# A change to a kernel

A Trainium2 kernel in raw Bass. Each change is traced through the code before it is run; then its result is given, and at the end why.

## The inputs

From the reference program:

~~~python
D_MODEL = 1024
BATCH = 1
SEQ = 1024
DEPTH = 1
D_MIX = D_MODEL
SSM_WIDTH = D_MIX // 2
SSM_GROUP = 16
SSM_GROUPS = SSM_WIDTH // SSM_GROUP
SSM_STATE = 64
MLA_HEADS = 4
QK_NOPE = 128
QK_ROPE = 64
QK_DIM = QK_NOPE + QK_ROPE
V_HEAD = 128
MLA_WIDTH = MLA_HEADS * V_HEAD
Q_LORA = 256
KV_LORA = 128
PLE_DIM = 256
ROPE_THETA = 10000.0
Q_BLOCK = 128
LN_EPS = 1e-5
RMS_EPS = 1e-6
DT_MIN = 1e-3
DT_MAX = 1e-1
MAX_POS_OFFSET = 4096
DEEPNORM_ALPHA = (2 * DEPTH) ** 0.25
DEEPNORM_BETA = (8 * DEPTH) ** -0.25
IN_SPLITS = (SSM_WIDTH, SSM_WIDTH, Q_LORA, KV_LORA, QK_ROPE, MLA_WIDTH)
D_IN = sum(IN_SPLITS)
IN_SPLIT_POINTS = tuple(int(v) for v in np.cumsum(IN_SPLITS)[:-1])
GRID_W = 64
HEAD_DIM = 64
N_HEADS_DIL = 8
N_HEADS_NA = 8
WIDTH_DIL = N_HEADS_DIL * HEAD_DIM
WIDTH_NA = N_HEADS_NA * HEAD_DIM
DIL_PATTERNS = ((128, 1), (512, 4), (2048, 16))
QUERY_BLOCK = 64
NA_ROWS_MAX = 8
NA_COLS = 16
T5_BUCKETS = 32
T5_MAX_DISTANCE = 1024
D_FF = 2816
CONV_WIDTH = 3
def setup_inputs(seed=0):
    out = dict(first_inputs(seed))
    for name, value in second_inputs(seed + 1).items():
        if name != "x":
            out[name + "_2"] = value
    return out
def setup_inputs(seed=0):
    import zlib
    import numpy as np
    out = dict(_drawn_inputs(seed))
    spreads = {}
    factors = {'a_re': 64.0,
     'a_im': 64.0,
     'log_dt': 64.0,
     'b_re': 64.0,
     'b_im': 64.0,
     'c_re': 64.0,
     'c_im': 64.0,
     'b_glu': 8.0,
     'q_norm_g': 8.0,
     'kv_norm_g': 8.0,
     'g_mix_2': 8.0,
     'g_ffn_2': 3.758,
     'conv_b_2': 8.0,
     'g_final_2': 2.704}
    for name, (base, spread) in spreads.items():
        noise = np.random.default_rng([zlib.crc32(name.encode()), seed]).standard_normal(out[name].shape)
        drawn = base * np.exp(spread * noise) if base else spread * noise
        out[name] = __import__('jax').numpy.asarray(drawn.astype(out[name].dtype))
    for name, factor in factors.items():
        out[name] = (out[name] * factor).astype(out[name].dtype)
    return out
~~~

## The kernel

This version passes the check below. Parts that the changes do not touch are left out, as marked.

~~~python
import math
from contextlib import ExitStack
import numpy as np
import concourse.bass as bass
from concourse import mybir
F32 = mybir.dt.float32
I32 = mybir.dt.int32
F32R = mybir.dt.float32r
ALU = mybir.AluOpType
ACT = mybir.ActivationFunctionType
P = 128
SEQ = 1024
D = 1024
FT = D // P
BANK = 512
# ... lines 16 to 23 left out
STEP = P // GC
# ... lines 25 to 27 left out
HEADS2, HD = 8, 64
N_UP = 22
# ... lines 30 to 43 left out
def program(nc, t, out):
    with ExitStack() as ctx:
        sems = {}
        def S(name):
            if name not in sems:
                sems[name] = ctx.enter_context(nc.semaphore(name))
            return sems[name]
# ... lines 51 to 60 left out
        ps = ctx.enter_context(nc.psum_tensor("ps", [P, 8, BANK], F32))
        def sb(name, cols, dt=F32):
            return ctx.enter_context(nc.sbuf_tensor(f"sb_{name}", [P, cols], dt))
        def page(a, n=1, off=0):
            return cols(a * PAGE + off, (a + n) * PAGE + off)
        def pages(a, n):
            return page(a, n).rearrange("p (k t) -> p k t", k=n)
# ... lines 68 to 71 left out
        ones = sb("ones", P)
        rope_c = sb("rope_c", 2)
        eps = sb("eps", 2)
        csilu = sb("csilu", 8)
        ada = sb("ada", 48)
# ... lines 77 to 82 left out
        ada_raw = sb("ada_raw", 48)
        pick = sb("pick", P)
        def V(name, k):
            a, _ = VEC[name]
            return vec[:, a + k:a + k + 1]
        def VV(name):
            a, n = VEC[name]
            return vec[:, a:a + n]
# ... lines 91 to 119 left out
        X2, X2_SUM = pages(42, FT), page(15)
# ... lines 121 to 127 left out
        DQ, DK, DVT = pages(28, 4), pages(24, 4), pages(38, 4)
        DV = cols(12 * PAGE, 12 * PAGE + 19 * BANK).rearrange("p (s d) -> p s d", s=19)
        DTAB = [32 * PAGE, 12 * PAGE + 19 * BANK]
        DSC = [page(35), page(37), page(38)]
        DPT, DPC = 39 * PAGE, 40 * PAGE
        QN2, ONT = pages(12, 4), pages(16, 4)
# ... lines 134 to 137 left out
        NB = cols(38 * PAGE, 41 * PAGE).rearrange("p (b i v r c) -> p b i v r c", b=2, i=2, v=2, r=16)
        COLM = cols(41 * PAGE, 41 * PAGE + 24)
        VTR = pages(16, 4)
        MRG, GT = pages(20, FT), pages(38, 2)
# ... lines 142 to 148 stand in the diff
        WR_1 = rounded_pages("w_parts_1", 36, 4)
        MH, ML = rounded_pages("mix_high", (15, 46, 48, 49, 42, 43, 44, 45), 8), \
            rounded_pages("mix_low", (16, 17, 18, 19, 24, 25, 26, 27), 8)
# ... lines 152 to 156 left out
        x_spill = nc.dram_tensor("residual", (D, SEQ), F32, kind="Internal").ap()\
            .rearrange("(k p) t -> p k t", p=P)
        relb, gains, zero = sb("relb", 8), sb("gains", 16), sb("zero", 1)
# ... lines 160 to 231 left out
        def attention_dve(dve, A, bufs, items, per_turn, turns, scale, before):
            SBUF, PTB = bufs
            n, step, used = len(items), 0, 0
            for what in steps_of(items, per_turn, turns):
# ... lines 236 to 238 left out
                if isinstance(what, str):
                    _, dst, times = turns[int(what)]
# ... lines 241 to 248 left out
                if i < n:
                    bias, w = items[i][1:3]
# ... lines 251 to 277 left out
        def attention_act(act, A, bufs, items, scale):
            SBUF, PTB = bufs
            n = len(items)
            for i in range(n + LAG):
                if i < n:
# ... lines 283 to 286 left out
                    act.activation(SBUF[i % NSB][:, 0:w], SBUF[i % NSB][:, 0:w], ACT.Exp,
                                   bias=stat[:, 4 + i % 4:5 + i % 4], scale=scale,
# ... lines 289 to 325 left out
        def dl_turned(u, i):
            near = DPT + 512 * (u % 2) + 256 * i
            return two_ranges(near, DPC + 512 * (u % 4) + 256 * i - near)
        def dl_pe(pe):
            for u in range(DL_UNITS + DL_OUT):
                if u < DL_UNITS:
                    hp, b = divmod(u, 8)
                    first = dl_window(b)[0]
# ... lines 334 to 383 left out
        def dl_dve(dve):
            for u in range(DL_UNITS + DL_OUT):
                if u < DL_UNITS:
# ... lines 387 to 392 left out
                    for i in range(2):
                        k = 2 * (u % 4) + i
                        near = dl_window(b)[2]
# ... lines 396 to 410 left out
        def dl_act(act):
            for u in range(DL_UNITS + DL_OUT):
# ... lines 413 to 427 left out
                if o >= 0 and o % 4 == 3:
                    hp, half = divmod(o // 4, 2)
# ... lines 430 to 443 left out
        def na_unit(u):
            hp, m = divmod(u, 8)
            first = max(m - 1, 0)
# ... lines 447 to 515 left out
        def na_act(act):
            for u in range(NA_UNITS + OUT_LAG):
# ... lines 518 to 537 left out
                if o >= 0 and o % 4 == 3:
                    hp, half = divmod(o // 4, 2)
# ... lines 540 to 563 left out
        def tiles_to(N, k):
            names = list(NORMS)
            return sum(NORMS[x] for x in names[:names.index(N)]) + k
        def norms_to(N):
            return list(NORMS).index(N) + 1
        def centred_to(N, k):
            return (FT if N == "ln_1" else 0) + k
        def quarters(x):
            return x.rearrange("p (j t) -> p j t", j=4)
        SPREAD = ps[:, 4:8, 0:256]
        def sum_tiles(pe, bank, ones_, x, start, stop):
            for j in range(4):
                mm = pe.matmul(ps[32 * j:32 * j + 32, bank, 0:256], ones_[:, 0:32], x[:, 256 * j:256 * j + 256],
                               start=start, stop=stop)
            return mm
# ... lines 579 to 582 left out
            return mm
        def norm_pe(pe, N, kts, src, ones_, centered, T, ready=None, parts=FT):
            if centered:
                for k in range(parts):
# ... lines 587 to 593 stand in the diff
                sum_tiles(pe, 2, ones_, T[k % 2], k == 0, k == kts - 1).then_inc(S("norm_square_used"), 1)
# ... lines 595 to 604 stand in the diff
            if k == 0:
                return
            dve.wait_ge(S("norm_square"), tiles_to(N, k + 1))
            if k >= 2:
# ... lines 609 to 655 stand in the diff
        BLOCKS_WIN = 32
        B_UKV, B_UQ, B_GLU, B_PP = 32, 33, 35, 37
        B_WOUT = 39
# ... lines 659 to 665 left out
        B_UP = B_WOUT2 + 8
        B_DOWN = B_UP + 2 * N_UP
# ... lines 668 to 670 left out
        def nth(b):
            return KINDS[:b - B_WOUT].count(KINDS[b - B_WOUT])
        @block.sync
        def _(sp):
            def load(b, q, src, cols=PAGE):
                sp.dma_start(ring[:, b % RING, 0:cols], src).then_inc(S(f"w_landed{b % RING}"), 16)
            def loads(base, first, srcs):
                for j, (src, cols) in enumerate(srcs):
                    if not (isinstance(first, int) and first + j < RING):
                        sp.wait_ge(S("w_used"), first + (j - RING + 1))
# ... lines 681 to 738 left out
            for hp in range(4):
                if hp >= 2:
                    sp.wait_ge(S("na_scores_read"), 16 * (hp - 1))
                for i in range(2):
                    for r in range(16):
                        first = min(max(r - 4, 0), 8)
                        src = bass.AP(t["rpb"].tensor, (15 * (2 * hp + i) + r - first) * P + 48, [[1, 8], [P, 8], [1, 24]])
# ... lines 746 to 755 left out
                sp.wait_ge(S("norm_ready"), tiles_to("final", k + 1))
# ... lines 757 to 805 left out
            pool.wait_ge(S("norm_ready"), tiles_to("q_norm", 2))
# ... lines 807 to 874 left out
        def _(act):
# ... lines 876 to 897 left out
            def z(tile, dst, func):
                act.wait_ge(S("z_tile"), tile + 1)
                src = two(2 * (tile % 2))
                if tile < 4:
                    dst = dst.rearrange("p (s n) -> p n s", s=STEP)
                    src = src.rearrange("p (n s) -> p n s", s=STEP)
                act.activation(dst, src, func).then_inc(S("z_free"), 1)
            def ada_read(a0, n):
# ... lines 906 to 955 left out
            for m in range(4):
                act.wait_ge(S("q_tile"), m + 1)
                act.activation(QN[:, m, :], two(2 * (m % 2)), ACT.Copy).then_inc(S("q_free"), 1)
# ... lines 959 to 969 left out
            for m in range(8):
                act.wait_ge(S("pp_tile"), m + 1)
                act.activation(PP[:, m, :], two(2 * (m % 2)), ACT.Copy).then_inc(S("pp_free"), 1)
                if m % 2:
                    act.activation(MH[4 + m // 2], GM[:, m // 2, :], ACT.Copy).then_inc(S("gm_high"), 1)
            for m in range(8):
                act.wait_ge(S("u_ready"), m + 1)
                act.activation(UH[m], XN[:, m, :], ACT.Copy).then_inc(S("u_high"), 1)
            ada_read(16, 8)
            for m in range(8):
# ... lines 980 to 1009 stand in the diff
                    src = two(2 * (m % 2))
                    if m < 4 and A == "na":
                        act.activation(QN2[:, m, :].rearrange("p (m r c) -> p m r c", m=8, c=8), by_tile(src),
                                       ACT.Copy, scale=HD ** -0.5).then_inc(S("na_qk_free"), 1)
                    elif m < 4:
                        act.activation(DQ[:, m, :].rearrange("p (b r j) -> p b r j", b=8, r=4),
                                       src.rearrange("p (b j r) -> p b r j", b=8, r=4),
                                       ACT.Copy, scale=HD ** -0.5).then_inc(S("dil_qk_free"), 1)
                    else:
                        keys = K2 if A == "na" else DK
                        act.activation(keys[:, m - 4, :], src, ACT.Copy).then_inc(S(f"{A}_qk_free"), 1)
                ada_read(a0, 8)
# ... lines 1022 to 1027 stand in the diff
                act.wait_ge(S("na_v_tiles"), j + 1)
                act.activation(VTR[:, j, :].rearrange("p (m r c) -> p m r c", m=8, c=8), by_tile(two(2 * j)), ACT.Copy)\
                    .then_inc(S("na_v_act"), 1)
            qk_tiles("na", 40)
            na_act(act)
            act.wait_ge(S("na_out_read"), 8)
            for k in range(FT):
                act.activation(BH[k], OAT[:, k, :] if k < 4 else ONT[:, k - 4, :], ACT.Copy).then_inc(S("h_high"), 1)
            def merge_body(i):
                for j in range(4):
                    for half in range(2):
                        act.wait_ge(S("gate_tile"), i * 8 + (2 * j + half + 1))
                        if not (isinstance(i, int) and i == 0 and j < 1):
                            act.wait_ge(S("gate_used"), i * 4 + j)
                        act.activation(GT[:, half, :], two(2 * half), ACT.Sigmoid)\
# ... lines 1043 to 1047 left out
            act.dma_start(X3, x_spill).then_inc(S("x2_back"), 16)
            for k in range(FT):
                high(k, "gate_used", k + 1, MRG)
            act.wait_ge(S("gains_made"), 2)
            for k in range(FT):
# ... lines 1053 to 1061 stand in the diff
                        act.wait_ge(S("up_tile"), i * 4 + (2 * j + half + 1))
                        if not (isinstance(i, int) and i == 0):
                            act.wait_ge(S("ffn_ready"), i * 2 + (j - 1))
                        n = i * 2 + j
                        act.activation(UPB[:, 2 * j + half, :], two(4 * j + 2 * half), ACT.Identity,
                                       scale=one(conv, n + (2 + half) * N_UP),
                                       bias=one(conv, n + (6 + half) * N_UP)).then_inc(S("up_centre"), 1)
# ... lines 1069 to 1074 left out
            act.wait_ge(S("up_tile"), 2 * N_UP)
            act.dma_start(X4, x_spill).then_inc(S("x3_back"), 16)
            act.wait_ge(S("ffn_ready"), N_UP)
            for kk in range(2 * N_UP):
                if N_UP + 3 <= kk < N_UP + 7:
                    act.wait_ge(S("x4_ready"), kk - N_UP - 2)
                    square_act(act, "final", kk - N_UP - 3, lambda k: X4[:, k, :], TEMPS_4)
                if kk >= 2:
                    act.wait_ge(S("down_used"), kk - 1)
                act.activation(AR[kk % 2], ACTV[:, kk % N_UP, :], ACT.Copy).then_inc(S("ffn_high"), 1)
# ... lines 1085 to 1092 stand in the diff
            def link(ins):
                chain[0] += 1
                ins.then_inc(S("dve_chain"), 1)
                dve.wait_ge(S("dve_chain"), chain[0])
            def tt(o, a, b, op):
                link(dve.tensor_tensor(o, a, b, op))
            def reduce_angle(a, n):
                link(dve.tensor_scalar(n, a, 1.0 / _TWO_PI, ROUND, ALU.mult, ALU.add))
                link(dve.tensor_scalar(n, n, ROUND, None, ALU.subtract))
                for part in (TP1, TP2, TP3):
                    link(dve.scalar_tensor_tensor(a, n, -part, a, ALU.mult, ALU.add))
                link(dve.tensor_scalar(a, a, PI_IN, -PI_IN, ALU.min, ALU.max))
# ... lines 1105 to 1260 left out
            dve.wait_ge(S("norm_ready"), tiles_to("q_norm", 2))
# ... lines 1262 to 1279 left out
            for m in range(4):
# ... lines 1281 to 1285 left out
                dve.sem_inc(S("glu_used"), 1)
            dve.wait_ge(S("cm_landed"), 16)
            attention_dve(dve, "mla", BUFS_1, *mla_items(), MLA_SCALE, lambda i: None)
            for k in range(4):
                dve.wait_ge(S("gm_high"), k + 1)
                dve.tensor_tensor(ML[4 + k], GM[:, k, :], MH[4 + k].bitcast(F32), ALU.subtract).then_inc(S("gm_split"), 1)
            for m in range(8):
                dve.wait_ge(S("wo_tile"), m + 1)
                dve.scalar_tensor_tensor(XN[:, m, :], XN[:, m, :], ALPHA, two(2 * (m % 2)),
                                         ALU.mult, ALU.add).then_inc(S("u_ready"), 1)
            for k in range(8):
                dve.wait_ge(S("u_high"), k + 1)
                dve.tensor_tensor(UL[k], XN[:, k, :], UH[k].bitcast(F32), ALU.subtract).then_inc(S("u_split"), 1)
            for i in range(2):
                for j in range(4):
                    m = 4 * i + j
                    dve.wait_ge(S("pg_free"), m + 1)
                    tt(X2[:, m, :], X2[:, m, :], PP[:, m, :], ALU.mult)
                    dve.tensor_tensor(X2[:, m, :], XN[:, m, :], X2[:, m, :], ALU.add)\
                        .then_inc(S("ple_ready"), 1)
                    dve.wait_ge(S("ple_ready"), m + 1)
                    if m:
                        if m > 1:
# ... lines 1309 to 1328 stand in the diff
            for s in range(19):
                dve.wait_ge(S("dil_v_turned"), s + 1)
                dve.tensor_copy(DV[:, s, :], ps[:, 5 + s % 3, :]).then_inc(S("dil_v_ready"), 1)
# ... lines 1332 to 1340 left out
            dve.wait_ge(S("ada_read"), 5)
            tt(ada[:, 32:48], ada_raw[:, 32:48], VV("b_ada")[:, 32:48], ALU.add)
            link(dve.scalar_tensor_tensor(gains[:, 8:16], ada[:, 32:40], 1.0, VV("g_ffn"), ALU.add, ALU.mult))
            dve.sem_inc(S("gains_made"), 1)
            for k in range(FT):
                dve.wait_ge(S("h_high"), FT + k + 1)
                dve.tensor_tensor(BL[k], OAT[:, k, :] if k < 4 else ONT[:, k - 4, :], BH[k].bitcast(F32),
                                  ALU.subtract).then_inc(S("h_split"), 1)
            def merge_body(i):
                for j in range(4):
# ... lines 1351 to 1356 left out
                    dve.tensor_tensor(pg(MRG, i * 4 + j), a, b, ALU.add).then_inc(S("gate_used"), 1)
# ... lines 1358 to 1360 left out
            low(2 * FT, lambda k: MRG[:, k, :])
            dve.wait_ge(S("x2_back"), 16)
            for m in range(FT):
# ... lines 1364 to 1373 stand in the diff
                    n = i * 2 + j
                    for half in range(2):
                        y, src = UPB[:, 2 * j + half, :], two(4 * j + 2 * half)
                        dve.wait_ge(S("up_centre"), i * 4 + (2 * j + half + 1))
                        dve.scalar_tensor_tensor(y[:, 1:], src[:, :SEQ - 1],
                                                 one(conv, n + (half * N_UP)), y[:, 1:],
                                                 ALU.mult, ALU.add).then_inc(S("up_left"), 1)
                        dve.wait_ge(S("up_left"), i * 4 + (2 * j + half + 1))
                        dve.scalar_tensor_tensor(y[:, :SEQ - 1], src[:, 1:],
                                                 one(conv, n + ((4 + half) * N_UP)), y[:, :SEQ - 1],
                                                 ALU.mult, ALU.add).then_inc(S("up_taps"), 1)
# ... lines 1385 to 1388 left out
            for kk in range(2 * N_UP + 1):
                if kk in (N_UP + 1, 2 * N_UP):
# ... lines 1391 to 1393 left out
                    for j in range(4):
                        x = X4[:, 4 * g + j, :]
                        dve.scalar_tensor_tensor(x, two(2 * j), ada[:, 40 + 4 * g + j:41 + 4 * g + j], x,
                                                 ALU.mult, ALU.add).then_inc(S("x4_ready"), 1)
                if N_UP + 4 <= kk < N_UP + 8:
                    square_dve(dve, "final", kk - N_UP - 4, TEMPS_4)
                if kk < 2 * N_UP:
# ... lines 1401 to 1409 stand in the diff
                pe.wait_ge(S(f"w_landed{b % RING}"), 16 * (b // RING + 1) if q is None else q * 16 + 16)
            def tile(bank, slot, rhs, kts=FT, at=0, start=True, stop=True, k0=0, step=P, give_back=False, ready=None,
                     between=None):
                for k in range(kts):
                    if ready:
                        ready(k)
                    if between and k == kts // 2:
                        between()
                    for nt in range(2):
                        mm = pe.matmul(ps[:, bank + nt, :], ring[:, slot, at + k * step:at + k * step + P],
                                       rhs(k0 + k)[:, nt * BANK:(nt + 1) * BANK],
                                       start=start and k == 0, stop=stop and k == kts - 1)
                        if give_back and k == 0 and nt == 0:
                            mm.then_inc(S("w_used"), 1)
                return mm
            def ada_column(a, back):
                pe.wait_ge(S("ada_summed"), a + 1)
                a0, n = [x for x in ADA_STAGES if x[0] <= a][-1]
                if a == a0 and a > 0:
                    pe.wait_ge(S("ada_read"), ADA_STAGES.index((a0, n)))
# ... lines 1430 to 1439 left out
            def products(bank, w_high, w_low, high, low, give_back=None, ready=None, low_ready=None, between=None):
                late = low_ready is not None
# ... lines 1442 to 1460 left out
            def tile3(bank, slot, give_back=None, waits=None, between=None):
                ready = None if waits is None else lambda k: pe.wait_ge(S("h_split"), waits + k + 1)
                return products(bank, WR[slot], WR[2 + slot], HH, HL, give_back, ready, None, between)
            def with_ada(tiles, base, a0, done, free, rhs, ready=None):
                for m in range(*tiles):
# ... lines 1466 to 1469 left out
                    tile(2 * (m % 2), b % RING, rhs, ready=ready if m == 0 else None, give_back=m > 0,
                         between=(lambda: ada_column(a0 + m - 1, "w_used")) if m else None).then_inc(S(done), 1)
# ... lines 1472 to 1477 left out
                     lambda k: pe.wait_ge(S("norm_ready"), tiles_to("ln_emb", k + 1)))
# ... lines 1479 to 1529 left out
            pe.wait_ge(S("norm_scaled"), tiles_to("kv_norm", 1))
            norm_pe(pe, "q_norm", 2, None, ones_q[:], False, TEMPS_2)
            pe.wait_ge(S("norm_ready"), tiles_to("kv_norm", 1))
# ... lines 1533 to 1546 left out
            pe.sem_inc(S("w_used"), 1)
            pe.wait_ge(S("norm_ready"), tiles_to("q_norm", 2))
# ... lines 1549 to 1556 left out
            pe.sem_inc(S("w_used"), 1)
# ... lines 1558 to 1566 left out
            pe.sem_inc(S("w_used"), 1)
# ... lines 1568 to 1578 left out
                    pe.sem_inc(S("w_used"), 1)
# ... lines 1580 to 1584 left out
            for m in range(8):
# ... lines 1586 to 1591 left out
                if m % 4 == 3:
                    pe.wait_ge(S("pp_tile"), m + 1)
                    pe.sem_inc(S("w_used"), 1)
            def mixed(k):
                pe.wait_ge(S("gs_split" if k < 4 else "gm_split"), k % 4 + 1)
            def split_with_ada(base, a0, done, free, before, high, low, ready, low_ready=None):
                for m in range(8):
                    n = nth(base + 2 * m)
                    pe.wait_ge(S("w_split"), n + 1)
# ... lines 1601 to 1604 left out
                    products(2 * (m % 2), WR_1[n % 2], WR_1[2 + n % 2], high, low, "w_used" if m else None,
                             None if m else ready, None if m else low_ready,
                             (lambda: ada_column(a0 + m - 1, "raw_used")) if m else None).then_inc(S(done), 1)
                ada_last(a0 + 7, "raw_used", "w_used")
            split_with_ada(B_WOUT, 16, "wo_tile", "u_ready", "pp_free", MH, ML, mixed)
            split_with_ada(B_WPG, 24, "pg_tile", "pg_free", "u_ready", UH, UL, lambda k: pe.wait_ge(S("u_high"), k + 1),
                           lambda k: pe.wait_ge(S("u_split"), k + 1))
# ... lines 1612 to 1626 stand in the diff
                else:
                    bank = 5 + s % 3
                    if s < 8:
                        src = lambda j: DVT[:, j, :].rearrange("p (i x r) -> p r i x", i=2, r=4)[:, s // 2, s % 2, :]
                    else:
                        first = P * (s - 7) - 64 if s < 15 else (0, 1, 6, 7)[s - 15] * P
                        src = lambda j: DVT[:, j, first:first + P]
                for j in range(4):
                    mm = pe.transpose(ps[:, bank, j * P:(j + 1) * P], src(j), ident[:])
                mm.then_inc(S(f"{A}_v_turned"), 1)
            def qk_tiles(A, base, a0):
                sets, banks = (8, 2) if A == "na" else (19, 3)
                for m in range(8):
                    n = nth(base + 2 * m)
                    pe.wait_ge(S("w_split"), n + 1)
# ... lines 1642 to 1645 left out
                    tile3(2 * (m % 2), n % 2, "w_used" if m else None,
                          between=(lambda: ada_column(a0 + m - 1, "raw_used")) if m else None)\
# ... lines 1648 to 1676 left out
                pe.sem_inc(S("w_used"), 1)
# ... lines 1678 to 1691 left out
            for m in range(8):
# ... lines 1693 to 1697 left out
                    tile3(2 * half, n % 2, "w_used" if m or half else None).then_inc(S("gate_tile"), 1)
# ... lines 1699 to 1702 left out
                for k in range(FT):
                    if m == 0:
                        pe.wait_ge(S("h_split"), FT + k + 1)
                    for q, (w_, x_) in enumerate(((0, BH), (0, BL), (2, BH))):
                        for nt in range(2):
# ... lines 1708 to 1710 left out
                            if k == 0 and q == 0 and nt == 0:
                                mm.then_inc(S("w_used"), 1)
                mm.then_inc(S("branch_tile"), 1)
            pe.wait_ge(S("branch_tile"), 8)
            pe.sem_inc(S("w_used"), 1)
            pe.wait_ge(S("gate_free"), 16)
            pe.wait_ge(S("gate_used"), 8)
            def wo2_body(i):
                first = isinstance(i, int) and i == 0
                for j in range(4):
                    n = nth(B_WOUT2 + j)
                    pe.wait_ge(S("w_split"), i * 4 + (n + 1))
                    if not (first and j < 2):
                        pe.wait_ge(S("x3_ready"), i * 4 + (j - 1))
                    start = first and j == 0
                    tile3(2 * (j % 2), n % 2, None if start else "w_used", 2 * FT if start else None)\
                        .then_inc(S("wo2_tile"), 1)
            wo2_body(0)
            with pe.Fori(1, 2) as i:
                wo2_body(i)
# ... lines 1731 to 1748 stand in the diff
            pe.wait_ge(S("up_tile"), 2 * N_UP)
            pe.sem_inc(S("w_used"), 1)
            pe.wait_ge(S("ffn_ready"), N_UP)
            for kk in range(2 * N_UP):
                g, k = divmod(kk, N_UP)
                n = nth(B_DOWN + kk // 2)
                pe.wait_ge(S("w_split"), n + 1)
                pe.wait_ge(S("ffn_split"), kk + 1)
                for m in range(4):
                    if k == 0 and g == 1:
                        pe.wait_ge(S("x4_ready"), m + 1)
# ... lines 1760 to 1767 left out
def kernel(**inputs):
# ... lines 1769 to 1826 left out
    onehot = _np.zeros((33, 2048), _np.float32)
    onehot[bucket, _np.arange(2048)] = 1.0
    onehot[32] = _np.where(times > 0, _np.log(_np.maximum(times, 1)), MASKED)
# ... lines 1830 to 1857 left out
~~~

## The check

Each version is built for the chip and then run in the instruction-level simulator with its race detector on. The run must end, and the outputs must be finite and agree with the reference within bounds. A version can fail by a data race, a semaphore race, a deadlock, NaN or inf, wrong values, a read of memory that it has not written, or a refusal by the build. The simulator fills memory that was never written with NaN and refuses most reads of bytes that still belong to an earlier tile.

## Change 1, to the kernel above

~~~diff
--- before.py
+++ after.py
@@ -142,7 +142,7 @@
         ACTV, UPB = pages(12, N_UP), pages(38, 4)
         TEMPS_4 = (page(42), page(43), page(44))
         TEMPS_5 = (page(28), page(29), page(30))
-        HV, HV2 = pages(24, FT), pages(20, FT)
+        HV, HV2, H4 = pages(24, FT), pages(20, FT), pages(16, 4)
         X3, X4 = pages(12, FT), pages(4, FT)
         HH, HL = rounded_pages("h_high", 4, FT), rounded_pages("h_low", 42, FT)
         WR = rounded_pages("w_parts", 34, 4)
@@ -587,7 +587,7 @@
                     ready(k)
                     mm = sum_tiles(pe, 0, ones_, src(k), k == 0, k == parts - 1)
                 mm.then_inc(S("norm_mean"), 1)
-                pe.wait_ge(S("norm_mean_read"), centred_to(N, FT) // FT)
+                pe.wait_ge(S("norm_stat_read"), centred_to(N, FT) // FT)
                 spread_tiles(pe, T[2][:, 0:256]).then_inc(S("norm_mean_spread"), 1)
             for k in range(kts):
                 pe.wait_ge(S("norm_square"), tiles_to(N, k + 1))
@@ -595,10 +595,15 @@
             pe.wait_ge(S("norm_rstd"), norms_to(N))
             spread_tiles(pe, T[2][:, 256:512]).then_inc(S("norm_spread"), 1)
         SUMMED = ("rms_ffn", "final")
+        ADDED = {"rms_ffn": 7, "final": 4}
         def added_to(N, k):
-            return (FT - 1) * (1 + SUMMED.index(N)) + max(k, 1)
+            return FT - 1 + (ADDED["rms_ffn"] - 1) * SUMMED.index(N) + max(k, 1)
+        def summed_to(N, k):
+            return tiles_to("rms_ffn", 0) + SUMMED.index(N) + k - ADDED[N] + 1
         def square_act(act, N, k, src, T):
-            if k >= 2:
+            if k - 2 >= ADDED[N]:
+                act.wait_ge(S("norm_square_used"), summed_to(N, k - 2))
+            elif k >= 2:
                 act.wait_ge(S("tile_added"), added_to(N, k - 2))
             act.activation(T[k % 2], src(k), ACT.Square).then_inc(S("norm_square"), 1)
         def square_dve(dve, N, k, T):
@@ -609,47 +614,57 @@
                 dve.wait_ge(S("tile_added"), added_to(N, k - 1))
             dve.tensor_tensor(T[2], T[0] if k == 1 else T[2], T[k % 2], ALU.add).then_inc(S("tile_added"), 1)
         def sum_pe(pe, N, T):
-            pe.wait_ge(S("tile_added"), added_to(N, FT - 1))
-            sum_tiles(pe, 2, ones[:], T[2], True, True).then_inc(S("norm_square_used"), 1)
+            pe.wait_ge(S("tile_added"), added_to(N, ADDED[N] - 1))
+            if N == "final":
+                pe.wait_ge(S("x4_ready"), 5)
+            sum_tiles(pe, 0, ones[:], T[2], True, False)
+            for k in range(ADDED[N], FT):
+                pe.wait_ge(S("norm_square"), tiles_to(N, k + 1))
+                sum_tiles(pe, 0, ones[:], T[k % 2], False, k == FT - 1).then_inc(S("norm_square_used"), 1)
             pe.wait_ge(S("norm_rstd"), norms_to(N))
             spread_tiles(pe, T[2][:, 256:512]).then_inc(S("norm_spread"), 1)
-        def norm_act(act, N, kts, src, dst, gain, bias, epscol, centered, T, then=None):
-            if N in SUMMED:
-                act.wait_ge(S("norm_square_used"), tiles_to(SUMMED[0], SUMMED.index(N) + 1))
-            else:
-                for k in range(kts):
-                    if centered:
-                        act.wait_ge(S("norm_centred"), centred_to(N, k + 1))
-                    if k >= 2:
-                        act.wait_ge(S("norm_square_used"), tiles_to(N, k - 1))
-                    act.activation(T[k % 2], src(k), ACT.Square).then_inc(S("norm_square"), 1)
-                act.wait_ge(S("norm_square_used"), tiles_to(N, kts))
+        def root_act(act, N, T, epscol):
+            act.wait_ge(S("norm_square_used"), summed_to(N, FT - 1))
+            act.activation(T[2][:, 256:512], ps[:, 0, 0:256], ACT.Sqrt, bias=eps[:, epscol:epscol + 1])\
+                .then_inc(S("norm_std"), 1)
+        def squares_act(act, N, kts, src, epscol, centered, T):
+            for k in range(kts):
+                if centered:
+                    act.wait_ge(S("norm_centred"), centred_to(N, k + 1))
+                if k >= 2:
+                    act.wait_ge(S("norm_square_used"), tiles_to(N, k - 1))
+                act.activation(T[k % 2], src(k), ACT.Square).then_inc(S("norm_square"), 1)
+            act.wait_ge(S("norm_square_used"), tiles_to(N, kts))
             act.activation(T[2][:, 256:512], ps[:, 2, 0:256], ACT.Sqrt, bias=eps[:, epscol:epscol + 1])\
                 .then_inc(S("norm_std"), 1)
+        def norm_act(act, N, kts, src, dst, gain, bias, epscol, centered, T):
+            squares_act(act, N, kts, src, epscol, centered, T)
             for k in range(kts):
                 act.wait_ge(S("norm_scaled"), tiles_to(N, k + 1))
-                if then and k > 0:
-                    then(k - 1)
                 if bias is None:
                     act.activation(dst(k), dst(k), ACT.Copy, scale=gain(k)).then_inc(S("norm_ready"), 1)
                 else:
                     act.activation(dst(k), dst(k), ACT.Identity, scale=gain(k), bias=bias(k))\
                         .then_inc(S("norm_ready"), 1)
-            if then:
-                then(kts - 1)
         def norm_dve(dve, N, kts, src, dst, centered, T):
+            rstd_dve(dve, N, kts, src, centered, T)
+            for k in range(kts):
+                dve.tensor_tensor(quarters(dst(k)), quarters(src(k)), SPREAD, ALU.mult).then_inc(S("norm_scaled"), 1)
+        def rstd_dve(dve, N, kts, src, centered, T, between=None):
             if centered:
                 dve.wait_ge(S("norm_mean"), centred_to(N, FT) // FT)
-                dve.tensor_copy(T[2][:, 0:256], ps[:, 0, 0:256]).then_inc(S("norm_mean_read"), 1)
+                dve.tensor_copy(T[2][:, 0:256], ps[:, 0, 0:256]).then_inc(S("norm_stat_read"), 1)
                 dve.wait_ge(S("norm_mean_spread"), centred_to(N, FT) // FT)
                 for k in range(kts):
                     dve.tensor_tensor(quarters(src(k)), quarters(src(k)), SPREAD, ALU.subtract)\
                         .then_inc(S("norm_centred"), 1)
+            if between:
+                between()
             dve.wait_ge(S("norm_std"), norms_to(N))
             dve.reciprocal(T[2][:, 256:512], T[2][:, 256:512]).then_inc(S("norm_rstd"), 1)
             dve.wait_ge(S("norm_spread"), norms_to(N))
-            for k in range(kts):
-                dve.tensor_tensor(quarters(dst(k)), quarters(src(k)), SPREAD, ALU.mult).then_inc(S("norm_scaled"), 1)
+        def y_ready(k):
+            return tiles_to("ln_1", 0) + max(2 * k, 1)
         TEMPS_1 = (page(24), page(25), page(26))
         TEMPS_2 = (page(44), page(45), page(46))
         TEMPS_3 = (page(12), page(13), page(14))
@@ -980,30 +995,40 @@
                 act.wait_ge(S("pg_tile"), m + 1)
                 act.activation(X2[:, m, :], two(2 * (m % 2)), ACT.Sigmoid).then_inc(S("pg_free"), 1)
             ada_read(24, 8)
-            norm_act(act, "ln_1", FT, lambda k: X2[:, k, :], lambda k: X2[:, k, :],
-                     lambda k: V("ln_g", k), lambda k: V("ln_b", k), 0, True, TEMPS_3)
+            squares_act(act, "ln_1", FT, lambda k: X2[:, k, :], 0, True, TEMPS_3)
             def high(k, ready, count, src):
                 act.wait_ge(S(ready), count)
                 act.activation(HH[k], src[:, k, :], ACT.Copy).then_inc(S("h_high"), 1)
-            act.wait_ge(S("gains_made"), 1)
-            act.wait_ge(S("norm_ready"), tiles_to("ln_1", FT))
-            act.dma_start(x_spill, X2).then_inc(S("x2_spilled"), 16)
-            norm_act(act, "rms_mix", FT, lambda k: X2[:, k, :], lambda k: HV[:, k, :],
-                     lambda k: gains[:, k:k + 1], lambda k: ada[:, k:k + 1], 1, False, TEMPS_3,
-                     lambda k: high(k, "norm_ready", tiles_to("rms_mix", k + 1), HV))
             act.wait_ge(S("pool_step"), POOL_STEP["dist_masked"])
             act.wait_ge(S("dist_tile"), 1)
-            far = ps[0:HEADS2, 4:8, :].rearrange("p b (x f) -> p b x f", f=4)[:, :, :, 3]
-            near = page(22)[0:HEADS2, 0:512]
-            every4 = page(22)[0:HEADS2, 512:1024]
-            act.activation(near[:, 191:256], ps[0:HEADS2, 5, 447:512], ACT.Copy).then_inc(S("dist_free"), 1)
-            act.activation(near[:, 256:320], ps[0:HEADS2, 6, 0:64], ACT.Copy).then_inc(S("dist_free"), 1)
-            act.activation(every4.rearrange("p (b x) -> p b x", b=4)[:, 0], far[:, 0], ACT.Copy).then_inc(S("dist_free"), 1)
-            act.activation(every4[:, 128:239], far[:, 1, 0:111], ACT.Copy).then_inc(S("dist_free"), 1)
-            act.activation(every4[:, 272:384], far[:, 2, 16:128], ACT.Copy).then_inc(S("dist_free"), 1)
-            act.activation(every4[:, 384:512], far[:, 3], ACT.Copy).then_inc(S("dist_free"), 1)
-            act.wait_ge(S("dist_free"), 6)
+            near, every4 = page(22)[0:HEADS2, 0:512], page(22)[0:HEADS2, 512:1024]
+            act.activation(near[:, 191:320], ps[0:HEADS2, 1, 0:129], ACT.Copy).then_inc(S("dist_free"), 1)
+            act.activation(every4[:, 0:239], ps[0:HEADS2, 3, 0:239], ACT.Copy).then_inc(S("dist_free"), 1)
+            act.activation(every4[:, 272:512], ps[0:HEADS2, 3, 272:512], ACT.Copy).then_inc(S("dist_free"), 1)
+            act.wait_ge(S("dist_free"), 3)
             act.dma_start(dist_dram, page(22)[0:HEADS2, :]).then_inc(S("dist_in_dram"), 16)
+            for k in range(FT):
+                act.wait_ge(S("norm_scaled"), tiles_to("ln_1", k + 1))
+                if k >= 2:
+                    act.wait_ge(S("norm_square_used"), tiles_to("rms_mix", k - 1))
+                act.activation(TEMPS_3[k % 2], X2[:, k, :], ACT.Square, bias=V("ln_b", k)).then_inc(S("norm_square"), 1)
+            def biased(k):
+                act.activation(HV[:, k, :], X2[:, k, :], ACT.Identity, bias=V("ln_b", k)).then_inc(S("norm_ready"), 1)
+            biased(0)
+            act.wait_ge(S("norm_square_used"), tiles_to("rms_mix", FT))
+            act.activation(TEMPS_3[2][:, 256:512], ps[:, 2, 0:256], ACT.Sqrt, bias=eps[:, 1:2]).then_inc(S("norm_std"), 1)
+            act.wait_ge(S("gains_made"), 1)
+            for k in range(FT):
+                if k + 1 < FT:
+                    biased(k + 1)
+                act.wait_ge(S("norm_scaled"), tiles_to("rms_mix", k + 1))
+                act.activation(HH[k], X2[:, k, :], ACT.Identity, scale=gains[:, k:k + 1], bias=ada[:, k:k + 1])\
+                    .then_inc(S("norm_ready"), 1)
+                if k >= 4:
+                    act.wait_ge(S("h_split"), k - 3)
+                act.activation(H4[:, k % 4, :], X2[:, k, :], ACT.Identity, scale=gains[:, k:k + 1], bias=ada[:, k:k + 1])\
+                    .then_inc(S("h_high"), 1)
+            act.dma_start(x_spill, HV).then_inc(S("x2_spilled"), 16)
             def qk_tiles(A, a0):
                 for m in range(8):
                     act.wait_ge(S(f"{A}_qk_tile"), m + 1)
@@ -1022,6 +1047,7 @@
             for j in range(2):
                 act.wait_ge(S("dil_v_tiles"), j + 1)
                 act.activation(DVT[:, j, :], two(2 * j), ACT.Copy).then_inc(S("dil_v_act"), 1)
+            act.wait_ge(S("x2_spilled"), 16)
             qk_tiles("dil", 32)
             dl_act(act)
             for j in range(2):
@@ -1053,9 +1079,14 @@
                 act.wait_ge(S("x3_ready"), k + 1)
                 square_act(act, "rms_ffn", k, lambda k: X3[:, k, :], TEMPS_5)
             act.dma_start(x_spill, X3).then_inc(S("x3_spilled"), 16)
-            norm_act(act, "rms_ffn", FT, lambda k: X3[:, k, :], lambda k: HV2[:, k, :],
-                     lambda k: gains[:, 8 + k:9 + k], lambda k: ada[:, 24 + k:25 + k], 1, False, TEMPS_5,
-                     lambda k: high(k, "norm_ready", tiles_to("rms_ffn", k + 1), HV2))
+            root_act(act, "rms_ffn", TEMPS_5, 1)
+            for k in range(FT):
+                act.wait_ge(S("norm_scaled"), tiles_to("rms_ffn", k + 1))
+                act.activation(HH[k], HV2[:, k, :], ACT.Identity, scale=gains[:, 8 + k:9 + k], bias=ada[:, 24 + k:25 + k])\
+                    .then_inc(S("h_high"), 1)
+            for k in range(FT):
+                act.activation(HV2[:, k, :], HV2[:, k, :], ACT.Identity, scale=gains[:, 8 + k:9 + k],
+                               bias=ada[:, 24 + k:25 + k]).then_inc(S("norm_ready"), 1)
             def up_body(i):
                 for j in range(2):
                     for half in range(2):
@@ -1085,8 +1116,7 @@
             for k in range(4, FT):
                 act.wait_ge(S("x4_ready"), k + 1)
                 square_act(act, "final", k, lambda k: X4[:, k, :], TEMPS_4)
-            norm_act(act, "final", FT, lambda k: X4[:, k, :], lambda k: X4[:, k, :],
-                     lambda k: V("g_final", k), None, 1, False, TEMPS_4)
+            root_act(act, "final", TEMPS_4, 1)
         @block.vector
         def _(dve):
             chain = [0]
@@ -1309,20 +1339,34 @@
                             dve.wait_ge(S("tile_added"), m - 1)
                         dve.tensor_tensor(X2_SUM, X2_SUM if m > 1 else X2[:, 0, :], X2[:, m, :], ALU.add)\
                             .then_inc(S("tile_added"), 1)
-            norm_dve(dve, "ln_1", FT, lambda k: X2[:, k, :], lambda k: X2[:, k, :], True, TEMPS_3)
-            dve.wait_ge(S("ada_read"), 3)
-            tt(ada[:, 0:32], ada_raw[:, 0:32], VV("b_ada")[:, 0:32], ALU.add)
-            link(dve.scalar_tensor_tensor(gains[:, 0:8], ada[:, 8:16], 1.0, VV("g_mix"), ALU.add, ALU.mult))
-            dve.sem_inc(S("gains_made"), 1)
-            norm_dve(dve, "rms_mix", FT, lambda k: X2[:, k, :], lambda k: HV[:, k, :], False, TEMPS_3)
-            def low(base, src):
+            def modulation_1():
+                dve.wait_ge(S("ada_read"), 3)
+                tt(ada[:, 0:32], ada_raw[:, 0:32], VV("b_ada")[:, 0:32], ALU.add)
+                link(dve.scalar_tensor_tensor(gains[:, 0:8], ada[:, 8:16], 1.0, VV("g_mix"), ALU.add, ALU.mult))
+                dve.sem_inc(S("gains_made"), 1)
+            rstd_dve(dve, "ln_1", FT, lambda k: X2[:, k, :], True, TEMPS_3, modulation_1)
+            for k in range(FT):
+                x = quarters(X2[:, k, :])
+                dve.scalar_tensor_tensor(x, x, V("ln_g", k), SPREAD, ALU.mult, ALU.mult).then_inc(S("norm_scaled"), 1)
+            rstd_dve(dve, "rms_mix", FT, None, False, TEMPS_3)
+            dve.tensor_copy(quarters(page(15)), SPREAD).then_inc(S("norm_stat_read"), 1)
+            dve.wait_ge(S("norm_stat_read"), 3)
+            def low_mix(k):
+                dve.wait_ge(S("h_high"), k + 1)
+                dve.tensor_tensor(HL[k], H4[:, k % 4, :], HH[k].bitcast(F32), ALU.subtract).then_inc(S("h_split"), 1)
+            for k in range(FT):
+                dve.wait_ge(S("norm_ready"), y_ready(k))
+                dve.tensor_tensor(X2[:, k, :], HV[:, k, :], page(15), ALU.mult).then_inc(S("norm_scaled"), 1)
+                if k:
+                    low_mix(k - 1)
+            low_mix(FT - 1)
+            def low(base, src, ready=None):
                 for k in range(FT):
+                    if ready:
+                        ready(k)
                     dve.wait_ge(S("h_high"), base + k + 1)
                     dve.tensor_tensor(HL[k], src(k), HH[k].bitcast(F32), ALU.subtract)\
                         .then_inc(S("h_split"), 1)
-            dve.wait_ge(S("x2_spilled"), 16)
-            dve.wait_ge(S("norm_scaled"), tiles_to("rms_mix", FT))
-            low(0, lambda k: HV[:, k, :])
             for j in range(2, 4):
                 dve.wait_ge(S("dil_v_tiles"), j + 1)
                 dve.tensor_copy(DVT[:, j, :], two(2 * j)).then_inc(S("dil_v_dve"), 1)
@@ -1364,10 +1408,11 @@
                 dve.wait_ge(S("wo2_tile"), m + 1)
                 dve.scalar_tensor_tensor(X3[:, m, :], two(2 * (m % 2)), ada[:, 16 + m:17 + m], X3[:, m, :],
                                          ALU.mult, ALU.add).then_inc(S("x3_ready"), 1)
-                square_dve(dve, "rms_ffn", m, TEMPS_5)
+                if m < ADDED["rms_ffn"]:
+                    square_dve(dve, "rms_ffn", m, TEMPS_5)
             dve.wait_ge(S("x3_ready"), 8)
             norm_dve(dve, "rms_ffn", FT, lambda k: X3[:, k, :], lambda k: HV2[:, k, :], False, TEMPS_5)
-            low(3 * FT, lambda k: HV2[:, k, :])
+            low(3 * FT, lambda k: HV2[:, k, :], lambda k: dve.wait_ge(S("norm_ready"), tiles_to("rms_ffn", k + 1)))
             dve.wait_ge(S("x3_spilled"), 16)
             with dve.Fori(0, N_UP // 2) as i:
                 for j in range(2):
@@ -1401,9 +1446,10 @@
                     dve.wait_ge(S("ffn_high"), kk + 1)
                     dve.tensor_tensor(AR[2 + kk % 2], ACTV[:, kk % N_UP, :],
                                       AR[kk % 2].bitcast(F32), ALU.subtract).then_inc(S("ffn_split"), 1)
-            for k in range(4, FT):
-                square_dve(dve, "final", k, TEMPS_4)
-            norm_dve(dve, "final", FT, lambda k: X4[:, k, :], lambda k: X4[:, k, :], False, TEMPS_4)
+            rstd_dve(dve, "final", FT, None, False, TEMPS_4)
+            for k in range(FT):
+                x = quarters(X4[:, k, :])
+                dve.scalar_tensor_tensor(x, x, V("g_final", k), SPREAD, ALU.mult, ALU.mult).then_inc(S("norm_ready"), 1)
         @block.tensor
         def _(pe):
             def block_landed(b, q=None):
@@ -1612,15 +1658,15 @@
             pe.wait_ge(S("ada_read"), 3)
             norm_pe(pe, "ln_1", FT, lambda k: X2_SUM, ones[:], True, TEMPS_3,
                     lambda k: pe.wait_ge(S("tile_added"), FT - 1), 1)
-            norm_pe(pe, "rms_mix", FT, None, ones[:], False, TEMPS_3)
-            pe.wait_ge(S("norm_scaled"), tiles_to("rms_mix", FT))
             pe.wait_ge(S("relb_landed"), 16)
             pe.wait_ge(S("onehot_landed"), 16)
-            for x in range(4):
-                mm = pe.matmul(ps[0:HEADS2, 4 + x, :], relb[0:33, :], page(20, 2)[0:33, x * BANK:(x + 1) * BANK],
-                               start=True, stop=True)
-            mm.then_inc(S("dist_tile"), 1)
-            pe.wait_ge(S("dist_free"), 6)
+            onehot = page(20, 2)[0:33, :]
+            pe.matmul(ps[0:HEADS2, 1, 0:129], relb[0:33, :], onehot[:, 959:1088], start=True, stop=True)
+            pe.matmul(ps[0:HEADS2, 3, :], relb[0:33, :], onehot.rearrange("p (x f) -> p f x", f=4)[:, 3, :],
+                      start=True, stop=True).then_inc(S("dist_tile"), 1)
+            norm_pe(pe, "rms_mix", FT, None, ones[:], False, TEMPS_3)
+            pe.wait_ge(S("dist_free"), 3)
+            pe.wait_ge(S("norm_stat_read"), 3)
             def values_turned(A, s):
                 if A == "na":
                     src, bank = lambda j: VTR[:, j, s * P:(s + 1) * P], 5 + s % 2
@@ -1731,18 +1777,34 @@
             pe.wait_ge(S("wo2_tile"), 8)
             pe.sem_inc(S("w_used"), 1)
             sum_pe(pe, "rms_ffn", TEMPS_5)
-            pe.wait_ge(S("norm_scaled"), tiles_to("rms_ffn", FT))
+            def up_first():
+                for late in (False, True):
+                    for m in range(2):
+                        n = nth(B_UP + m)
+                        pe.wait_ge(S("w_split"), n + 1)
+                        for k in range(FT):
+                            pe.wait_ge(S("h_split" if late else "h_high"), 3 * FT + k + 1)
+                            for w_ in (0,) if late else (0, 2):
+                                for nt in range(2):
+                                    mm = pe.matmul(ps[:, 2 * m + nt, :], WR[n % 2 + w_][:, k * P:(k + 1) * P],
+                                                   (HL if late else HH)[k][:, nt * BANK:(nt + 1) * BANK],
+                                                   start=not late and k == 0 and w_ == 0, stop=late and k == FT - 1)
+                                    if late and m and k == 0 and nt == 0:
+                                        mm.then_inc(S("w_used"), 1)
+                        if late:
+                            mm.then_inc(S("up_tile"), 1)
+                pe.wait_ge(S("norm_scaled"), tiles_to("rms_ffn", FT))
             def up_body(i):
                 first = isinstance(i, int) and i == 0
-                for j in range(2):
+                if first:
+                    up_first()
+                for j in range(1 if first else 0, 2):
                     for half in range(2):
                         n = nth(B_UP + 2 * j + half)
                         pe.wait_ge(S("w_split"), i * 4 + (n + 1))
                         if not first:
                             pe.wait_ge(S("up_taps"), i * 4 + (2 * j + half - 3))
-                        start = first and j == 0 and half == 0
-                        tile3(4 * j + 2 * half, n % 2, None if start else "w_used", 3 * FT if start else None)\
-                            .then_inc(S("up_tile"), 1)
+                        tile3(4 * j + 2 * half, n % 2, "w_used").then_inc(S("up_tile"), 1)
             up_body(0)
             with pe.Fori(1, N_UP // 2) as i:
                 up_body(i)
~~~

### Trace

1. Hunks in order.
- New `H4 = pages(16, 4)`.
- `norm_mean_read` becomes `norm_stat_read`.
- `ADDED`, `added_to`, `summed_to`, `square_act` and `sum_pe` are recounted. The two summed norms move from PSUM bank 2 to bank 0.
- `norm_act` and `norm_dve` are split into `squares_act`, `root_act` and `rstd_dve`. `y_ready` is new.
- ACT ln_1/rms_mix: distance table through banks 1 and 3, HV holds the biased y, HH and H4 are made from X2, and HV is spilled.
- ACT waits `x2_spilled` before `qk_tiles("dil")`.
- rms_ffn: HH is written first, HV2 afterwards. In final, ACT does only the squares and the root.
- DVE: ln_g folded in, SPREAD copied to page 15, `low_mix`, and `norm_ready` for final.
- PE: distance matmuls before rms_mix, and `up_first`.

2. Does `norm_stat_read` count correctly? The copy in `rstd_dve` gives 1 for ln_emb and 2 for ln_1, matching `centred_to(N, FT) // FT`: 8//8 and 16//8. The page 15 copy gives 3. DVE and PE both wait for 3, and only DVE increments it.

3. Distance table. The old near parts were bank 5 columns 447..511, global 959..1023, and bank 6 columns 0..63, global 1024..1087. The new `onehot[:, 959:1088]` is the same 129 columns, placed at 191:320. The old `far` was element 4x+3; the new rearrange picks `[:, 3, :]`, 512 values. Pieces 0:128 plus 111 give 0:239; block 2 from 16 gives 272; the end is 512. Each output fits one bank (129 and 512 fp32), with 33 contraction rows. Three ACT reads increment `dist_free` to 3, and both waits ask for 3.

4. Do banks 1 and 3 collide? The last pg tile used banks 2 and 3, and its sigmoid precedes the ln_1 squares on ACT. PE reaches the distance matmuls only after ln_1's `norm_rstd`. DVE then reads banks 4 to 7, and ACT has finished bank 2's root. During rms_mix PE writes bank 2 while ACT reads 1 or 3. Separate banks.

5. Deadlock around the distance step? ACT waits `dist_tile` before the rms_mix squares; PE issues it right after ln_1's spread, needing `relb_landed` and `onehot_landed`. Whether those loads, or pool's `dist_masked`, wait on an rms_mix count is in left-out lines. Nothing printed makes such a cycle.

6. The `norm_ready` sequence relative to ln_1's base: y0=1, y1=2, HH0=3, y2=4, HH1=5, y3=6, up to y7=14, HH6=15, HH7=16. `max(2 * k, 1)` gives 1, 2, 4, ..., 14, exactly the y indices. The total of 16 equals two norms of 8, so later counts hold. Before DVE overwrites X2[k] it has y_k complete, and all squares precede `norm_std`.

7. Progress of that pipeline. k=0: ACT issues y1, then waits scaled 1, which needs only y0. DVE's scaled 2 needs y1, then `low_mix(0)` needs h_high 1. k=4: ACT needs h_split 1, given after scaled 2. k=7: h_split 4, given after scaled 5. No cycle.

8. HL[k] shares page 42+k with X2[k]. `low_mix` waits h_high k+1, attached to the H4 activation, the second and last X2[k] reader after the HH activation. The Trainium skill, "ScalarE/VectorE/GpSimdE queues are strict FIFO" in PSUM — Partial Sum Buffer, supports HH preceding H4. The slot H4[k%4] is rewritten only after h_split k-3, the reader of tile k-4. H4's former contents, `UL` on 16..19, were consumed by PE in the pg tiles, whose `pg_tile` ACT has waited for.

9. Is HV complete when `act.dma_start(x_spill, HV)` is issued, with no `norm_ready` wait before it? ACT has waited scaled rms_mix 8, whose DVE instruction waited y_7. So all eight tiles are landed transitively. Pages 24..31 are next written by DK and DQ, after ACT's `x2_spilled` 16. The spilled value is y with gain and bias, as before.

10. Arithmetic: X2 = (x-mean)·g·rstd. Square with bias `ln_b` gives y². HV = X2+b, then HV times page 15, then gain and shift. Page 15 is laid out by `quarters`, the same column order as SPREAD. Its old data, X2_SUM, was read by PE before `norm_mean`. `scalar_tensor_tensor(x, x, V(..), SPREAD)` has one PSUM tensor input, which is legal.

11. PE no longer waits rms_mix `norm_scaled`. Banks 4-7 are released by `norm_stat_read` 3, banks 1 and 3 by `dist_free` 3, and bank 2 by the root before `norm_rstd`. HH/HL are guarded by `h_split` in the first tile's ready wait, assuming the unseen V caller passes it as before.

12. rms_ffn sums. DVE adds k=1..6: `tile_added` goes from 7 to 13, and `added_to("rms_ffn", 6)` = 13. PE then writes bank 0; tile m=6 in banks 0,1 was read before `square_dve(6)`, while m=7 uses 2,3. The k=7 square adds with start False per quadrant. `summed_to(rms_ffn, 7)` = base+1, one increment. ACT at k=7 rewrites T[1] after add 5. Clean.

13. final sums. Adds go to 16, and `added_to("final", 3)` = 7+6+3 = 16. Increments for k=4..7 are base+2..base+5, as `summed_to` gives. ACT k=5 waits add 3; k=6 waits base+2; k=7 base+3. Bank 0 is guarded by `x4_ready` 5, tile 4's read. T[2] is overwritten by the root only after base+5, so PE is done reading it.

14. `norm_ready` for final now comes from DVE, earlier ones from ACT. Can the two mix? DVE waited `norm_ready` through rms_ffn 8 in `low`, so ACT's increments had all landed. `norm_scaled` for final disappears, and no printed wait needs it.

15. `up_first`. Early pass: m=0 in banks 0,1 and m=1 in banks 2,3, w_ 0 and 2 times HH. The late pass adds WR high times HL. Start occurs once per bank, and open groups lie in different banks. Bank 0's root read precedes `norm_std`; tile 7's read of banks 2,3 precedes scaled 1. `h_high` is 24+k+1 after three groups of 8. Both weight parities are available from the initial `w_used`, as the old tile 1 waited its split before giving one back. Late m=1 gives back block 0 after its last read; the next tile gives back block 1. Banks 4-7 wait for `norm_scaled`.

16. HV2 in place on ACT: it is rewritten after the HH reads in program order, with no wait on those reads. `low` waits both the matching `norm_ready` and h_high. ACTV's overlap with HV2 and X3 follows `low` and `x3_spilled`.

17. Weighing. No fault was found on the printed lines. The riskiest new access is HL[k] over X2[k] with H4 recycled, closed by `dve.wait_ge(S("h_high"), k + 1)` and `act.wait_ge(S("h_split"), k - 3)`. What remains open is the unseen sync and pool gating of the earlier distance step. The forecast is that it passes.

Verdict before the run: it passes the check (chance of passing: 82 in 100).

### Result

The version passed the check. It also gave the right result on a Trainium2 chip.

## Why change 1 passed

A near version failed with a data race:

~~~text
PsumBankConflict: PSUM bank conflict (core 0): PE WRITE(ps) and the earlier DVE READ(ps) both use PSUM bank 2, partitions 0-31, and nothing orders them: the earlier instruction is DVE instruction #1062 and engine PE is only synchronized with DVE instructions through #1061.
[cut]
~~~

From that version to this one:

~~~diff
--- before.py
+++ after.py
@@ -616,13 +616,15 @@
         def sum_pe(pe, N, T):
             pe.wait_ge(S("tile_added"), added_to(N, ADDED[N] - 1))
-            sum_tiles(pe, 2, ones[:], T[2], True, False)
+            if N == "final":
+                pe.wait_ge(S("x4_ready"), 5)
+            sum_tiles(pe, 0, ones[:], T[2], True, False)
             for k in range(ADDED[N], FT):
                 pe.wait_ge(S("norm_square"), tiles_to(N, k + 1))
-                sum_tiles(pe, 2, ones[:], T[k % 2], False, k == FT - 1).then_inc(S("norm_square_used"), 1)
+                sum_tiles(pe, 0, ones[:], T[k % 2], False, k == FT - 1).then_inc(S("norm_square_used"), 1)
             pe.wait_ge(S("norm_rstd"), norms_to(N))
             spread_tiles(pe, T[2][:, 256:512]).then_inc(S("norm_spread"), 1)
         def root_act(act, N, T, epscol):
             act.wait_ge(S("norm_square_used"), summed_to(N, FT - 1))
-            act.activation(T[2][:, 256:512], ps[:, 2, 0:256], ACT.Sqrt, bias=eps[:, epscol:epscol + 1])\
+            act.activation(T[2][:, 256:512], ps[:, 0, 0:256], ACT.Sqrt, bias=eps[:, epscol:epscol + 1])\
                 .then_inc(S("norm_std"), 1)
         def squares_act(act, N, kts, src, epscol, centered, T):
~~~

The easiest place to break is `sum_pe`. The kernel before the change started its sum after the eighth tile's add, which DVE issues after its PSUM reads, so bank 2 was already free. With `ADDED` the rms_ffn sum starts at `tile_added` 7 + 6 = 13, the add for m=6. DVE may then still be reading `two(2 * (m % 2))` for m=7, which is banks 2 and 3.

The near version summed into bank 2. Its message says PE is synchronized through DVE #1061 while DVE #1062 reads bank 2. Those are likely the m=6 add and the m=7 `scalar_tensor_tensor`; the message names neither.

This version sums into bank 0. For rms_ffn the last DVE reader of bank 0 is m=6, issued before that add, and the add also waits for a square that follows `x3_ready` 7. For final, `tile_added` 16 comes before the second group's reads, so `pe.wait_ge(S("x4_ready"), 5)` waits for tile 4, that group's reader of banks 0 and 1. ACT's root reads bank 0 too, and PE waits `norm_rstd` before `up_first` reuses it.

The rule, from the message and PSUM — Partial Sum Buffer: two engines must be ordered on a shared bank and quadrant.

The trace in hindsight. The forecast was right. Steps 12 and 13 decided it: "tile m=6 in banks 0,1 was read before `square_dve(6)`, while m=7 uses 2,3", and "Bank 0 is guarded by `x4_ready` 5". Their counts 13, 16 and base+1 to base+5 recount correctly. Step 17 ranked HL over X2 as riskiest, though the near version broke at the bank.

Step 4 is false in "During rms_mix PE writes bank 2 while ACT reads 1 or 3": PE's sums wait `norm_square`, and ACT issues those squares only after its three table reads and `dist_free` 3.

Step 5's doubt about left-out sync and pool waits is settled by the pass, as is step 11's assumption about the unseen V caller. Step 15's initial `w_used` is the printed `pe.sem_inc(S("w_used"), 1)` before `sum_pe`; the weight splitting that it releases is in left-out lines.

To carry over. When a PSUM sum is allowed to start after fewer DVE adds, list the DVE reads issued after the last awaited add, and check that the sum's bank is not among them or has its own wait.
